# A change to a kernel

A Trainium2 kernel in Tile. Each change is traced through the code before it is run; then its result is given, and at the end why.

## The inputs

From the reference program:

~~~python
D_MODEL = 2048
BATCH = 1
SEQ = 256
DEPTH = 1
HEAD_DIM = 128
SB_HEADS = 8
DSA_HEADS = 8
IDX_HEADS = 16
IDX_DIM = 64
TOPK_MAX = 256
D_FF = 5632
CONV_WIDTH = 3
Q_BLOCK = 128
ROPE_THETA = 10000.0
NORM_EPS = 1e-6
N_MOD = 6
SB_WIDTH = SB_HEADS * HEAD_DIM
DSA_WIDTH = DSA_HEADS * HEAD_DIM
IDX_Q_WIDTH = IDX_HEADS * IDX_DIM
IN_SPLIT_SIZES = (SB_WIDTH, SB_WIDTH, SB_WIDTH, DSA_WIDTH, DSA_WIDTH, DSA_WIDTH,
                  IDX_Q_WIDTH, IDX_DIM, IDX_HEADS, D_MODEL, D_MODEL)
IN_WIDTH = 3 * SB_WIDTH + 3 * DSA_WIDTH + IDX_Q_WIDTH + IDX_DIM + IDX_HEADS + 2 * D_MODEL
N_META = 16
CONV_W = D_MODEL // 2
N_CONV_GROUPS = 16
CONV_K = 3
RWKV_W = D_MODEL // 2
HEAD_N = 64
N_RWKV_HEADS = RWKV_W // HEAD_N
DECAY_LORA = 96
AAA_LORA = 96
GATE_LORA = 256
FFN_K = 3
RMS_EPS = 1e-6
GN_EPS = 64e-5
DECAY_SCALE = math.exp(-0.5)
CONV_COLS = 3 * CONV_W
RWKV_COLS = 3 * RWKV_W + DECAY_LORA + AAA_LORA + GATE_LORA
IN_COLS = CONV_COLS + RWKV_COLS
def setup_inputs(seed=0):
    out = dict(first_inputs(seed))
    for name, value in second_inputs(seed + 1).items():
        if name != "x":
            out[name + "_2"] = value
    return out
def setup_inputs(seed=0):
    import zlib
    import numpy as np
    out = dict(_drawn_inputs(seed))
    spreads = {}
    factors = {'conv_b': 4.674,
     'w_decay_up_2': 8.0,
     'a_up_2': 3.4,
     'k_k_2': 8.0,
     'ln_x_w_2': 2.995,
     'ln_x_b_2': 7.735}
    for name, (base, spread) in spreads.items():
        noise = np.random.default_rng([zlib.crc32(name.encode()), seed]).standard_normal(out[name].shape)
        drawn = base * np.exp(spread * noise) if base else spread * noise
        out[name] = jnp.asarray(drawn.astype(out[name].dtype))
    for name, factor in factors.items():
        out[name] = (out[name] * factor).astype(out[name].dtype)
    return out
~~~

## The kernel

This version passes the check below. Parts that the changes do not touch are left out, as marked.

~~~python
import math
from collections import deque
from contextlib import ExitStack
import numpy as np
import concourse.bass as bass
import concourse.tile as tile
from concourse import mybir
F32 = mybir.dt.float32
F32R = mybir.dt.float32r
I32 = mybir.dt.int32
AF = mybir.ActivationFunctionType
ALU = mybir.AluOpType
PSUM = bass.MemoryType.PSUM
D = 2048
KT = 16
S = 256
NMETA = 16
T2 = S + NMETA
# ... lines 19 to 25 left out
NQ = 4
FQ = FT // NQ
EPS = 1e-6
GN_EPS = 64e-5
DECAY = math.exp(-0.5)
NEG = -1.0e30
MAGIC_RSQ = float(0x5F3759DF)
RAWB = 4
WB = 7
LEAD = 6
NA = 83
NP = 26
PAD = 48
NC = 5
CW = 64 * NC
NB = 8
NEX = 14
HOP = 2
NTD = 6
PEQ = ((2, 4, 6), (2, 4, 6), (2, 4, 6), (1, 3, 5))
SPE = 2
BUSY = 3
PY = 2
GY = 2
# ... lines 50 to 55 stand in the diff
    ("gpm", 16), ("cw2", 24), ("mu", 28), ("w0", 8), ("a0", 8), ("k_k", 8), ("k_a", 8), ("r_k", 8),
    ("ln_w", 8), ("ln_b", 8), ("gpost", 16), ("gpre", 16), ("cffn", 132), ("gpf", 16),
    ("invq", 1), ("invi", 1), ("sgn", 1), ("kmask", 1),
]
PC = {}
# ... lines 61 to 65 left out
CM_LIST = [
    ("ident", 128), ("ones", 128), ("tri", 128), ("past", 128), ("npast", 128), ("ncaus", 128), ("bones", 128),
    ("st", 64), ("sti", 64), ("id64", 64), ("m0", 64),
    ("l0", 64), ("l1", 64), ("l2", 64), ("l3", 64), ("l4", 64), ("l5", 64), ("scan", T2),
# ... lines 70 to 76 left out
def _const_masks():
# ... lines 78 to 83 left out
    put("ident", a == b)
# ... lines 85 to 92 left out
    put("sti", s <= t)
    put("id64", s == t)
    put("m0", (s // 2 == t // 2) & (s % 2 == 1) & (t % 2 == 0))
    for lv in range(6):
        m = 1 << lv
        put(f"l{lv}", (t // (2 * m) == s // (2 * m)) & ((t // m) % 2 == 1) & ((s // m) % 2 == 0))
    sc = np.ones(T2)
    sc[0] = 0
    sc[NMETA::64] = 0
# ... lines 102 to 108 stand in the diff
        self.epi = epi
        self.pre = pre
        self.nk = sum(c[1] for c in chunks)
# ... lines 112 to 118 stand in the diff
        self.dbg = dbg
        e = ctx.enter_context
        self.cp = e(tc.tile_pool(name="const", bufs=1))
        self.rp = e(tc.tile_pool(name="raw", bufs=RAWB))
        self.wp = e(tc.tile_pool(name="w", bufs=WB))
        self.apool = e(tc.tile_pool(name="act", bufs=NA))
        self.yp = e(tc.tile_pool(name="tiny", bufs=24))
        self.ctx = ctx
        self.phase = None
        self.h2d = e(tc.tile_pool(name="h2d", bufs=1, space=bass.MemoryType.DRAM)).tile([KT, 128, TH], F32, name="h2d")
        self.pg = e(tc.tile_pool(name="pg", bufs=4, space=PSUM))
        self.pm = e(tc.tile_pool(name="pm", bufs=4, space=PSUM))
        e(tc.manual_schedule())
        self.enter(0)
        self.first = {}
        self.fill = deque()
        self.epis = []
        self.ticks = 0
        self.nact = 3
        self.bg = None
        self.clock = 0
        self.busy = False
        self.ada_done = set()
    def enter(self, ph):
        if self.phase is not None:
# ... lines 144 to 146 left out
        if ph == 0:
            self.cpool = e(tc.tile_pool(name="first", bufs=8))
            self.capool = e(tc.tile_pool(name="facc", bufs=2))
        elif ph == 1:
            self.accp = e(tc.tile_pool(name="acc", bufs=1))
            self.adap = e(tc.tile_pool(name="ada", bufs=3))
            self.sub1 = e(ExitStack())
            e = self.sub1.enter_context
            self.sp = e(tc.tile_pool(name="sc", bufs=8))
            mp = e(tc.tile_pool(name="score", bufs=1))
            self.sscore = mp.tile([128, 384], F32, name="sscore")
            self.smask = mp.tile([128, 384], F32, name="smask")
        elif ph == 2:
            self.pp = e(tc.tile_pool(name="pair", bufs=NP))
            self.bp = e(tc.tile_pool(name="small", bufs=NB))
# ... lines 162 to 168 stand in the diff
    def p(self):
        return self.pp.tile([128, CW], F32, name="p", tag="p")
    def vp(self):
        return self.pp.tile([128, CW], F32, name="v", tag="v", bufs=4)
    def b(self):
        return self.bp.tile([128, 64], F32, name="b", tag="b")
    def a(self, dt=F32):
        return self.apool.tile([128, T2], dt, name="a", tag="a")
# ... lines 177 to 180 left out
    def mps(self):
        return self.pm.tile([128, 512], F32, name="m", tag="m")
# ... lines 183 to 188 left out
    def act(self, out, in_, f=AF.Copy, **kw):
        self.nc.scalar.activation(out, in_, f, **kw)
    def tt(self, out, a, b, op):
        self.nc.vector.tensor_tensor(out, a, b, op)
    def mul(self, out, a, b):
        self.tt(out, a, b, ALU.mult)
    def add(self, out, a, b):
        self.tt(out, a, b, ALU.add)
    def sub(self, out, a, b):
        self.tt(out, a, b, ALU.subtract)
    def ts(self, out, a, s1, s2=None, op0=ALU.mult, op1=ALU.add):
        if s2 is None:
            self.nc.vector.tensor_scalar(out, a, s1, None, op0)
        else:
            self.nc.vector.tensor_scalar(out, a, s1, s2, op0, op1)
    def stt(self, out, a, s, b, op0=ALU.mult, op1=ALU.add):
        self.nc.vector.scalar_tensor_tensor(out, a, s, b, op0, op1)
    def mm(self, out, l, r, start=True, stop=True):
        self.nc.tensor.matmul(out, l, r, start=start, stop=stop)
    def split(self, src, n, scale=None):
        hi, lo = self.a(F32R), self.a(F32R)
        if scale is None:
            self.act(hi[:, :n], src)
            self.sub(lo[:, :n], src, hi[:, :n].bitcast(F32))
        else:
            self.act(hi[:, :n], src, scale=scale)
            self.stt(lo[:, :n], src, scale, hi[:, :n].bitcast(F32), ALU.mult, ALU.subtract)
        return hi, lo
    def rsq(self, y, v, q, iters):
# ... lines 218 to 228 left out
        for _ in range(iters):
# ... lines 230 to 232 left out
    def rsq_steps(self, y, v, q):
        nv = self.nc.vector
        nv.tensor_scalar(q.bitcast(I32), v.bitcast(I32), 1, None, ALU.logical_shift_right)
        nv.tensor_scalar(y.bitcast(I32), q.bitcast(I32), -1.0, float(0x5F1FFFF9), ALU.mult, ALU.add)
        for c0, c1 in ((-0.703952253, 0.703952253 * 2.38924456), (-0.5, 1.5)):
            yield
# ... lines 239 to 258 stand in the diff
    def bg_step(self):
        if self.bg is not None:
            try:
                next(self.bg)
            except StopIteration:
                self.bg = None
    def bg_until(self, m):
        while m not in self.ada_done:
            self.bg_step()
    def later(self, g):
        it = [g, 0]
        self.fill.append(it)
        return it
    def soon(self, g, hop=HOP):
        self.epis.append([g, self.ticks + hop])
    def step_epis(self):
        self.ticks += 1
        live = []
        for it in self.epis:
            if it[1] <= self.ticks:
                try:
                    it[1] = self.ticks + (next(it[0]) or HOP)
                except StopIteration:
                    continue
            live.append(it)
        self.epis = live
    def force(self, d, k):
        while k not in d:
# ... lines 287 to 289 left out
    def advance(self):
        self.clock += 1
        self.step_epis()
        if self.clock % 7 % 2 == 0 and not self.busy:
            self.bg_step()
        n = 0
        for it in list(self.fill):
            if n >= self.nact:
                break
            n += 1
# ... lines 300 to 307 stand in the diff
        if gens is None:
            while self.fill or self.epis:
                self.advance()
            return
        gens = list(gens)
        while any(g in self.fill for g in gens):
            self.advance()
    def run(self, jobs):
        order = []
        i = 0
        while i < len(jobs):
            grp = [jobs[i]]
            while jobs[i].group is not None and i + len(grp) < len(jobs) and jobs[i + len(grp)].group == jobs[i].group:
                grp.append(jobs[i + len(grp)])
            i += len(grp)
            per = []
            for j in grp:
                sl, k = [], 0
                for ci, (_, nk) in enumerate(j.chunks):
                    for o in range(0, nk, 4):
                        n = min(4, nk - o)
                        sl.append((j, ci, o, k, n))
                        k += n
                per.append(sl)
            for r in range(max(len(p) for p in per)):
                for p in per:
                    if r < len(p):
                        order.append(p[r])
        chunks = []
        for j in jobs:
            for ci in range(len(j.chunks)):
                if j.group != "h1":
                    chunks.append((j, ci))
        left = {}
        for j, ci, o, k, n in order:
            key = k // 4 if j.group == "h1" else (id(j), ci)
            left[key] = left.get(key, 0) + 1
        raw, wt = {}, {}
        nc = self.nc
        st = {"dma": 0, "free": RAWB - KT // 4, "hi": 0, "split": 0}
        def pump_dma():
            while st["dma"] < len(chunks) and st["free"] > 0 and len(self.first) == KT // 4:
                j, ci = chunks[st["dma"]]
                ap, nk = j.chunks[ci]
                t = self.rp.tile([128, KT, 128], F32, name="raw", tag="raw")
                nc.sync.dma_start(t[:, :nk, :], ap)
                raw[id(j), ci] = t
                st["dma"] += 1
                st["free"] -= 1
        def pump_hi(upto):
            while st["hi"] < min(upto, len(order)):
                j, ci, o, k, n = order[st["hi"]]
                key = id(j), ci
                if j.group == "h1":
# ... lines 362 to 372 left out
        def pump_lo(upto):
            while st["split"] < min(upto, st["hi"]):
                j, ci, o, k, n = order[st["split"]]
                hi, r, key = wt[st["split"]]
                lo = self.wp.tile([128, 4, 128], F32R, name="wlo", tag="wlo")
                self.sub(lo[:, :n], r, hi[:, :n].bitcast(F32))
                wt[st["split"]] = (hi, lo)
                st["split"] += 1
                left[key] -= 1
                if left[key] == 0:
                    if j.group != "h1":
# ... lines 384 to 388 left out
        ps = {}
        for i, (j, ci, o, k, n) in enumerate(order):
            if j.group == "h1":
                j.need(k + n)
# ... lines 393 to 396 left out
            if id(j) not in ps:
                if j.pre is not None:
                    j.pre()
                ps[id(j)] = [self.pg.tile([128, 512], F32, name="g", tag="g") for _ in j.outs]
            if j.need is not None:
                j.need(min(j.nk, k + n + 4))
            hi, lo = wt.pop(i)
            for q in range(n):
                kk = k + q
# ... lines 406 to 417 stand in the diff
                self.mm(out, lo[:, q], mh, start=False, stop=(kk == a0 + n0 - 1))
            if k + n == j.nk:
                j.epi(*ps.pop(id(j)))
            self.advance()
    def load_consts(self):
# ... lines 423 to 426 left out
        self.ident, self.ones = self.cmm("ident"), self.cmm("ones")
        self.mod = self.cp.tile([128, 6, KT], F32, name="mod")
        ca = self.tiny(16)
        c0, _ = PC["c"]
        c = self.pc[:, c0:c0 + 16]
        self.act(ca, c, AF.Tanh, scale=0.5)
        self.csil = self.cp.tile([128, KT], F32, name="csil")
        self.stt(self.csil, ca, 1.0, c, ALU.add, ALU.mult)
        self.ts(self.csil, self.csil, 0.5)
        mu0, _ = PC["mu"]
        self.imu = self.cp.tile([128, 28], F32, name="imu")
        self.ts(self.imu, self.pc[:, mu0:mu0 + 28], -1.0, 1.0)
        self.hb = self.cp.tile([128, 16], F32, name="hb")
        w0, _ = PC["w0"]
        self.ts(self.hb, self.pc[:, w0:w0 + 16], 0.5)
        ka0, _ = PC["k_a"]
        self.ika = self.cp.tile([128, 8], F32, name="ika")
        self.ts(self.ika, self.pc[:, ka0:ka0 + 8], -1.0, 1.0)
    def load_x(self):
        self.x = [self.a() for _ in range(KT)]
        for i in range(KT):
            self.nc.sync.dma_start(self.x[i][:, :S], self.ap["xT"][i])
    def ada(self, m, plus_one=False):
# ... lines 450 to 453 left out
        def fetch(i):
# ... lines 455 to 457 left out
            q.append(r)
        for i in range(depth):
            fetch(i)
        for i in range(2 * KT):
            r = q.popleft()
            k, o = i // 2, (i % 2) * w
            for so in range(0, w, step):
                s, s2 = slice(o + so, o + so + step), slice(so, so + step)
                if k == 0:
                    self.ts(acc[:, s], r[:, s2], self.csil[:, 0:1])
# ... lines 468 to 473 left out
        for g in range(4):
            ps = self.mps()
# ... lines 476 to 481 left out
    def modcols(self, m, g, ps, plus_one):
        b0, _ = PC["b_ada"]
# ... lines 484 to 489 left out
    def accum(self, acc, q, n):
        if acc is not None:
            self.nc.gpsimd.tensor_tensor(q[:, :n], q[:, :n], acc[:, :n], ALU.add)
        return q
    def sumsq(self, acc, src, i, n, scale=None):
        q = self.a()
        if scale is None:
            self.act(q[:, :n], src, AF.Square)
# ... lines 498 to 503 left out
    def toksum(self, groups, tiles=(0, 128)):
        ps = self.mps()
# ... lines 506 to 513 left out
        ps = self.mps()
# ... lines 515 to 522 left out
    def rope_tables(self):
# ... lines 524 to 526 left out
        two = 2.0 * math.pi
# ... lines 528 to 591 left out
    def qi_epi(self, j):
        def epi(ps):
# ... lines 594 to 634 left out
    def v_epi(self, store, h):
        def epi(ps):
# ... lines 637 to 649 left out
    def sb_gen(self, h):
        scale = 128.0 ** -0.5
        while h not in self.va:
# ... lines 653 to 662 left out
        self.act(e, e, AF.Exp, scale=-1.0)
# ... lines 664 to 687 left out
        hi, lo = self.split(yp[:, :S], S)
        store[h] = (hi[:, :S], lo[:, :S])
    def dsa_gen(self, h):
        scale = 128.0 ** -0.5
        while h not in self.vb or self.g_idx in self.fill:
# ... lines 693 to 697 left out
        L = self.sc()
        self.stt(L, lp[:, :384], scale, self.smask)
        nm, sm, rs = self.tiny(), self.tiny(), self.tiny()
        segs = ((0, 128), (128, 384))
        for i, (lo, hi) in enumerate(segs):
            self.nc.vector.tensor_reduce(nm[:, i:i + 1], L[:, lo:hi], mybir.AxisListType.X, ALU.max, negate=True)
        yield 2
        for i, (lo, hi) in enumerate(segs):
            self.act(L[:, lo:hi], L[:, lo:hi], AF.Exp, bias=nm[:, i:i + 1], accum_out=sm[:, i:i + 1])
        self.nc.vector.reciprocal(rs[:, 0:2], sm[:, 0:2])
        for i, (lo, hi) in enumerate(segs):
# ... lines 709 to 718 left out
    def build_mixer(self):
# ... lines 720 to 725 left out
        def wj(epi, pre=None, group=None):
# ... lines 727 to 730 left out
        wj(self.kw_epi, group="h1")
# ... lines 732 to 736 left out
        def cp_epi(store, hh):
            def epi(ps):
# ... lines 739 to 742 left out
        def rp_epi(store, hh):
            def epi(ps):
# ... lines 745 to 771 left out
        for j in range(KT):
# ... lines 773 to 777 left out
            jobs.append(Job([(ap["w_a"][j], 8)], mva, S, wa_epi, pre=(lambda: self.drain(sbg)) if j == 0 else None))
        for j in range(KT):
# ... lines 780 to 786 left out
            jobs.append(Job([(ap["w_b"][j], 8)], mvb, S, wb_epi, pre=(lambda: self.drain(dsg)) if j == 0 else None))
# ... lines 788 to 790 left out
        def wo_pre():
# ... lines 792 to 796 left out
            g0, _ = PC["g_ffn"]
# ... lines 798 to 807 left out
        for j in range(KT):
            def epi(ps, j=j):
# ... lines 810 to 836 left out
    def build_ffn1(self):
# ... lines 838 to 865 left out
        hid = {}
        up, down = [], []
        for i in range(FT):
# ... lines 869 to 890 left out
            mv = lambda k: self.force(self.hx, k)
            up.append([Job([(ap["w_up"][2 * i], KT)], mv, SX, ea, pre=norm2 if i == 0 else None, group=g),
                       Job([(ap["w_up"][2 * i + 1], KT)], mv, SX, eb, group=g)])
        for q in range(NQ):
            dj = []
            for j in range(KT):
                def mv(k, q=q):
                    return self.force(hid, q * FQ + k)
                def epi(ps, j=j, q=q):
# ... lines 900 to 903 left out
                dj.append(Job([(ap["w_down"][q, j], FQ)], mv, S, epi,
                              pre=(lambda: self.bg_until(5)) if (q == 0 and j == 0) else None,
                              group="d1" if q == NQ - 1 and j < DG else None))
# ... lines 907 to 919 left out
        z, hi, lo, p, q = self.a(), self.a(F32R), self.a(F32R), self.a(), self.a()
# ... lines 921 to 930 left out
    def meta_prep(self):
# ... lines 932 to 935 left out
        a0, b0 = PC["g_final"][0], PC["gpm"][0]
# ... lines 937 to 952 left out
        ps = self.toksum([[self.s1], [self.s2]])
# ... lines 954 to 992 left out
    def shifted(self, ps, ci, pad=False, skip=0):
# ... lines 994 to 1008 left out
    def build_rwkv(self):
# ... lines 1010 to 1014 left out
        def wj(epi, pre=None, group=None, skip=0):
            mv = (lambda k: tuple(t[:, skip:T2] for t in mvn(k))) if skip else mvn
# ... lines 1017 to 1019 left out
        def lora_epi(i):
            def epi(ps):
                self.drain([self.g_fn])
                def g():
# ... lines 1024 to 1027 left out
                    elif i >= 2:
                        self.act(t, t, AF.Tanh, scale=0.5)
                        yield
                        self.ts(t, t, 1.0, None, ALU.add)
# ... lines 1032 to 1035 left out
                    self.sub(lo, t, hi.bitcast(F32))
                    lora[i] = (hi, lo)
                self.start_epi(g())
            return epi
# ... lines 1040 to 1042 left out
        for i in range(4):
            wj(lora_epi(i), pre=pre0 if i == 0 else None, group="n2", skip=SK if i >= 2 else 0)
        self.yr = {}
        self.pgens = []
        def pair_jobs(p):
            st = {}
            for nm, off in (("r", 0), ("k", 8), ("v", 16)):
                def epi(ps, st=st, nm=nm, ci=off + p):
                    def g():
                        st[nm] = yield from self.shifted(ps, ci, pad=(nm == "v"), skip=SK if nm == "r" else 0)
                    self.start_epi(g())
                wj(epi, skip=SK if nm == "r" else 0)
            def lepi(pd, pa, pgt, st=st, p=p):
                def g():
                    td, ta, g = self.a(), self.a(), self.a()
                    self.act(td, pd[:, :T2], AF.Tanh, scale=0.5, bias=self.hb[:, p:p + 1])
                    self.act(ta, pa[:, :T2], AF.Tanh, scale=0.5, bias=self.hb[:, 8 + p:9 + p])
                    self.act(g, pgt[:, :T2], scale=0.5)
                    yield
                    self.ts(td, td, -0.5 * DECAY, -0.5 * DECAY)
                    self.ts(ta, ta, 0.5, 0.5)
                    st["lw"], st["a"], st["g"] = td, ta, g
                self.start_epi(g())
                self.pgens.append(self.later(self.pair_gen(p, st)))
            jobs.append(Job([(ap["lora"][p], 4)], lambda k: self.force(lora, k), T2, lepi, outs=[(0, 1), (1, 1), (2, 2)]))
        def conv_jobs(i):
            st = {}
            def c_epi(ps, st=st):
                t = self.a()
                self.mul(t[:, SK:T2], ps[:, :T2 - SK], self.r2[:, SK:T2])
                self.mul(t[:, SK:T2], t[:, SK:T2], self.r2[:, SK:T2])
                st["c"] = t
            def h_epi(ps, st=st, i=i):
                def g():
                    t, u = self.a(), self.a()
                    self.mul(t[:, SK:T2], ps[:, :T2 - SK], st["c"][:, SK:T2])
                    w = [self.pcol("cw2", q * 8 + i) for q in range(3)]
                    yield
                    self.act(u[:, :TH], t[:, OFF:T2], scale=w[2])
                    yield
                    self.stt(u[:, :TH], t[:, OFF - 1:T2 - 1], w[1], u[:, :TH])
                    self.stt(u[:, :TH], t[:, OFF - 2:T2 - 2], w[0], u[:, :TH])
                    yield
                    self.mul(u[:, :TH], u[:, :TH], self.r2[:, OFF:T2])
                    st["u"] = u
                self.start_epi(g())
            def b_epi(ps, st=st, i=i):
                def g():
                    t = self.a()
                    self.act(t[:, :TH], ps[:, :TH])
                    yield
                    while "u" not in st:
                        yield
                    u = st["u"]
                    self.mul(u[:, :TH], u[:, :TH], t[:, :TH])
                    self.dump(f"yc{i}", u[:, :TH])
                    yield
                    hi, lo = self.a(F32R), self.a(F32R)
                    self.act(hi[:, :TH], u[:, :TH])
                    yield
                    self.sub(lo[:, :TH], u[:, :TH], hi[:, :TH].bitcast(F32))
                    self.yc[i] = (hi[:, :TH], lo[:, :TH])
                self.start_epi(g())
            wj(c_epi, skip=SK)
            wj(h_epi, skip=SK)
            wj(b_epi, skip=OFF)
        self.yc = {}
# ... lines 1110 to 1117 stand in the diff
        while len(st) < 6:
            yield
        r, k, v, lw, av, gv = (st.pop(n) for n in ("r", "k", "v", "lw", "a", "g"))
        bones = self.cmm("bones")
        W = slice(PAD, CW)
        def padded():
# ... lines 1124 to 1148 stand in the diff
        self.ts(av_[:, 0:1], kk[:, 0:1], -1.0)
        self.ts(av_[:, NMETA:T2:64], kk[:, NMETA:T2:64], -1.0)
        self.mul(bv, kk, av)
        self.mul(bv, bv, Pi)
        yield
        self.ts(av, av, self.pcol("k_a", p), self.ika[:, p:p + 1])
        self.mul(kp, k, av)
        self.mul(kt[:, W], kp, Pi)
        self.mul(rt[:, W], r, P)
        yield
# ... lines 1159 to 1165 stand in the diff
        def outer(ps, l, rr):
            for c, e in units:
                self.mm(ps[H[e], C[c]], l[H[e], C[c]], rr[H[e], C[c]])
        def mk(name, n=NC):
            return self.cmm(name)[:, None, :].to_broadcast([128, n, 64])
        def v3(t, c0=0):
# ... lines 1172 to 1189 stand in the diff
                for e in range(2):
# ... lines 1191 to 1203 stand in the diff
            T, TT, AB = self.p(), self.p(), self.p()
            R["TT"] = TT
            self.act(AB, pA[:, :CW])
            self.mul(v3(T), v3(pB), mk("m0"))
            self.add(v3(T), v3(T), mk("id64"))
            self.mul(v3(TT), v3(pA), mk("l0"))
# ... lines 1210 to 1220 stand in the diff
                X = self.p()
                self.act(X[:, w], px[:, w])
# ... lines 1223 to 1229 stand in the diff
                    for c, e in un:
                        self.mm(pn[H[e], C[c]], TT[H[e], C[c]], X[H[e], C[c]])
                    self.add(T[:, w], T[:, w], pn[:, w])
# ... lines 1233 to 1239 stand in the diff
            return C[c] if e == 0 else C[(c - 1) % NC]
# ... lines 1241 to 1246 stand in the diff
                    self.mm(ur[H[e], 0:64], at[H[e], C[c]], Sm[H[e], 0:64], stop=False)
                self.mm(ur[H[e], 0:64], AK[H[e], C[c]], vt[H[e], tc_(c, e)], start=Sm is None)
            RH = self.b()
            self.act(RH[:, 0:64], ur[:, 0:64])
# ... lines 1251 to 1263 stand in the diff
                if c < NC - 1:
                    self.mm(yps[h, 64:128], btt[h, tc_(c, e)], U[h, 0:64], stop=False)
                    self.mm(yps[h, 64:128], ktt[h, tc_(c, e)], vt[h, tc_(c, e)], start=False)
                if Sm is not None:
                    self.mm(yps[h, 0:64], Sm[h, 0:64], rt[h, C[c]], stop=False)
                self.mm(yps[h, 0:64], U[h, 0:64], RB[h, C[c]], start=Sm is None, stop=False)
                self.mm(yps[h, 0:64], vt[h, tc_(c, e)], RK[h, C[c]], start=False)
            if c < NC - 1:
                Sn = self.b()
                if Sm is not None:
                    self.stt(Sn[:, 0:64], yps[:, 64:128], pend[:, c:c + 1], Sp[:, 0:64])
# ... lines 1275 to 1294 stand in the diff
        self.mul(y, y, yy[:, :TH])
        self.ts(y, y, self.pcol("ln_w", p), self.pcol("ln_b", p))
        yield
        self.add(y, y, bonus[:, :TH])
        self.mul(y, y, gv[:, OFF:T2])
        yield
        hi, lo = self.a(F32R), self.a(F32R)
        self.act(hi[:, :TH], y)
        yield
        self.sub(lo[:, :TH], y, hi[:, :TH].bitcast(F32))
# ... lines 1305 to 1307 left out
    def build_out2(self):
# ... lines 1309 to 1311 left out
        st = {}
# ... lines 1313 to 1318 left out
        for j in range(KT):
# ... lines 1320 to 1325 left out
            jobs.append(Job([(ap["w_out_2"][j, :, 0:8], 8)], lambda k: self.force(self.yc, k), TH, epi1,
                            pre=self.load_h2 if j == 0 else None, group="o1" if j < DG else None))
        for j in range(KT):
            def epi(ps, j=j):
                def g():
# ... lines 1331 to 1337 left out
                    self.act(q2[:, :TH], m[:, :TH], AF.Square, scale=self.pcol("gpost", j))
                    self.act(m[:, :TH], m[:, :TH], scale=self.pcol("gpost", j))
# ... lines 1340 to 1348 left out
            jobs.append(Job([(ap["w_out_2"][j, :, 8:16], 8)], lambda k: self.yr[k], TH, epi,
                            pre=(lambda: self.drain(self.pgens)) if j == 0 else None))
        self.st2 = st
        return jobs
    def post_mix(self):
        st = self.st2
        tiles = (0, 128, TH - 128)
        def spread(y):
            ps = self.mps()
            for j in range(2):
                self.mm(ps[:, 128 * j:128 * j + 128], y[:, j:j + 1].to_broadcast([128, 128]), self.ident)
            self.mm(ps[:, S:TH], y[:, 2:3].to_broadcast([128, 128]), self.ident[:, 128 - HALO:128])
            return ps
        while len(self.hm) < KT:
            self.step_epis()
        v, q, r1 = self.tiny(), self.tiny(), self.tiny()
        self.ts(v[:, :3], self.toksum([st["mm"]], tiles), 1.0 / D, EPS)
# ... lines 1366 to 1369 left out
        def later():
# ... lines 1371 to 1380 left out
            self.ts(v[:, :3], t[:, :3], 1.0 / D, EPS)
# ... lines 1382 to 1389 left out
        def first(j):
# ... lines 1391 to 1399 left out
            self.act(hi[:, :TH], h[:, :TH], scale=self.pcol("gpre", j))
            mid[j] = hi
        def need(k):
            while len(self.n3) < k:
# ... lines 1404 to 1409 left out
        self.need3 = need
    def build_ffn2(self):
        ap = self.ap
        self.n3 = {}
        hid = {}
        def pre():
# ... lines 1416 to 1418 left out
        for i in range(FT):
            st = {}
            def eg(ps, st=st, i=i):
                self.drain([self.g_r2])
                def g():
# ... lines 1424 to 1427 left out
                    self.act(t[:, :S], u[:, 2:TH], scale=w[2])
# ... lines 1429 to 1432 left out
                    yield from self.silu2(st, t, S)
                self.start_epi(g())
            def eu(ps, st=st, i=i):
                def g():
                    u = self.a()
                    self.mul(u[:, :S], ps[:, :S], self.rb2[:, HALO:TH])
                    yield
                    while "a" not in st:
                        yield
# ... lines 1442 to 1452 stand in the diff
            up.append([Job([(ap["w_gu_2"][2 * i], KT)], lambda k: self.n3[k], TH, eg,
                           pre=pre if i == 0 else None, group=g, need=nd),
                       Job([(ap["w_gu_2"][2 * i + 1], KT)],
                           lambda k: tuple(t[:, HALO:TH] for t in self.n3[k]), S, eu, group=g, need=nd)])
        self.f = {}
        for q in range(NQ):
            dj = []
            for j in range(KT):
                def epi(ps, j=j, q=q):
                    if q == 0:
                        self.f[j] = self.a()
# ... lines 1464 to 1470 stand in the diff
                        self.act(self.f[j][:, :S], self.f[j][:, :S], scale=self.pcol("gpf", j))
                        if j == KT - 1:
                            self.fs.append(z)
# ... lines 1474 to 1480 stand in the diff
        self.dump("h3", [t[:, :TH] for t in self.h2])
        self.enter(4)
        rps = self.bcast(self.rstat(self.fs))
        r = self.a()
# ... lines 1485 to 1497 left out
    def start(self):
        nc = self.nc
        self.load_consts()
        chunks = {}
        seq = [(g, kq, m) for g in range(4) for kq in range(8) for m in (1, 0)]
        pos = [0]
        def fetch():
# ... lines 1505 to 1509 left out
            src = self.ap["w_ada"][256 * kq:256 * kq + 256, m * D + 512 * g:m * D + 512 * g + 512]
            nc.sync.dma_start(t, src.rearrange("(k p) c -> p k c", p=128))
            chunks[g, kq, m] = t
            if (kq, m) == (7, 0):
                t = self.rp.tile([128, KT, 128], F32, name="raw", tag="raw")
                src = self.ap["w_in"][0:4, :, 4 * g:4 * g + 4, :].rearrange("n p k c -> p n k c")
                nc.sync.dma_start(t.rearrange("p (n k) c -> p n k c", k=4), src)
                self.first[g] = t
        for _ in range(4):
# ... lines 1519 to 1523 left out
        src = self.ap["positions"]
        nc.sync.dma_start(self.p32[:, :S], bass.AP(tensor=src.tensor, offset=src.offset, ap=[[0, 128], [1, S]]))
        for _ in range(4):
            fetch()
        cb = self.cpool.tile([128, 128 * len(PEK)], F32, name="cb", tag="cb", bufs=1)
# ... lines 1529 to 1531 left out
        gm = self.cp.tile([128, KT], F32, name="gm", tag="gm", bufs=2)
        g0, _ = PC["g_mix"]
        h = self.h
        def xnorm():
            pa, pb = self.mps(), self.mps()
# ... lines 1537 to 1548 left out
            self.ts(v[:, 0:1], pa[:, 0:1], 1.0 / D, EPS)
            self.ts(v[:, 1:2], pb[:, 0:1], 1.0 / D, EPS)
# ... lines 1551 to 1556 left out
        side = self.chain(xnorm(), self.rope_tables())
# ... lines 1558 to 1588 left out
        def finish(g):
# ... lines 1590 to 1593 left out
            ts, his = {}, {}
# ... lines 1595 to 1620 left out
        st = steps()
        def need(k):
# ... lines 1623 to 1629 left out
    def bg_chain(self):
        while len(self.h) < KT:
            yield
        for _ in range(5):
# ... lines 1634 to 1637 left out
        yield from self.ada(3)
        yield from self.ada(5, True)
    def chain(self, *gens):
        for g in gens:
            yield from g
    def all(self, upto=99):
# ... lines 1644 to 1654 left out
        next(r)
        self.bg = self.bg_chain()
        for _ in r:
# ... lines 1658 to 1661 left out
_W = {
    "w_in": (89, 128, KT, 128), "w_ada": (D, 6 * D), "w_a": (KT, 128, 8, 128), "w_b": (KT, 128, 8, 128),
    "w_o": (KT, 128, KT, 128), "w_up": (2 * FT, 128, KT, 128), "w_down": (NQ, KT, 128, FQ, 128),
    "w_in_2": (52, 128, KT, 128), "lora": (8, 128, 4, 128), "w_out_2": (KT, 128, KT, 128),
    "w_gu_2": (2 * FT, 128, KT, 128), "w_down_2": (NQ, KT, 128, FQ, 128),
}
def _blocks(w, order=None):
    k, n = w.shape
    b = w.reshape(k // 128, 128, n // 128, 128).transpose(2, 1, 0, 3)
    if order is not None:
        b = b[order]
# ... lines 1673 to 1680 left out
def layout(inp):
# ... lines 1682 to 1694 left out
    cols = [kw, qi]
    for h in range(NH):
        for s in range(3):
            cols.append(w[:, o[s] + 128 * h:o[s] + 128 * h + 128])
    for h in range(NH):
        for s in range(3, 6):
            cols.append(w[:, o[s] + 128 * h:o[s] + 128 * h + 128])
    for s in (9, 10):
        for j in range(KT):
            cols.append(w[:, o[s] + 128 * j:o[s] + 128 * j + 128])
    out["w_in"] = _blocks(np.concatenate(cols, 1))
# ... lines 1706 to 1711 left out
    def down(a):
        return np.ascontiguousarray(a.reshape(NQ, FQ, 128, KT, 128).transpose(0, 3, 2, 1, 4))
    out["w_down"] = down(g["w_down"][0])
    w2 = g["w_in_2"]
    rw = w2[:, 3072:]
    cols = [_padcols(rw[:, 3072:3168], 128), _padcols(rw[:, 3168:3264], 128), rw[:, 3264:3392], rw[:, 3392:3520]]
    def conv(i):
        for s in (1, 2, 0):
            cols.append(w2[:, 1024 * s + 128 * i:1024 * s + 128 * i + 128])
# ... lines 1721 to 1729 stand in the diff
    out["w_out_2"] = _blocks(g["w_out_2"])
    out["w_gu_2"] = _blocks(g["w_gate_up_2"], inter)
    out["w_down_2"] = down(g["w_down_2"])
    pc = np.zeros((128, NPC), np.float32)
# ... lines 1734 to 1748 left out
    for n, k in (("w0", "w0_2"), ("a0", "a0_2"), ("k_k", "k_k_2"), ("k_a", "k_a_2"), ("ln_w", "ln_x_w_2"),
# ... lines 1750 to 1764 left out
def kernel(**inputs):
    import concourse.bacc as _bacc
    from concourse.bass_utils import run_bass_kernel_spmd as _run
# ... lines 1768 to 1770 left out
    for name, a in arrays.items():
        ap[name] = nc.dram_tensor(name, a.shape, mybir.dt.from_np(a.dtype), kind="ExternalInput").ap()
    ap["yT"] = nc.dram_tensor("yT", (KT, 128, S), F32, kind="ExternalOutput").ap()
# ... lines 1774 to 1778 left out
~~~

## The check

Each version is built for the chip and then run in the instruction-level simulator with its race detector on. The run must end, and the outputs must be finite and agree with the reference within bounds. A version can fail by a data race, a semaphore race, a deadlock, NaN or inf, wrong values, a read of memory that it has not written, or a refusal by the build. The simulator fills memory that was never written with NaN and refuses most reads of bytes that still belong to an earlier tile. Tile gives a tile its slot at its first write; tiles of one tag take their slots in the order in which the code first writes them, while other ready work may be reordered; a deadlock over slots is found when the kernel is built. The race detector takes semaphore waits and drains, with what follows from them, as order. Queue order serves between TensorE's matmuls and transposes, except in the row-tile case below; on another engine it does not order a compute instruction's write after an earlier compute instruction's read, whatever the distance. It also counts as data races, when nothing orders them, two engines on one PSUM bank and 32-partition quadrant, reads included; two matmuls from different row tiles of one tiling mode into one bank and quadrant; and two Pool instructions in which different Q7 cores both read or both write the same 16 partitions, the cores being counted from each operand's start partition. A wait on an engine's compute instruction covers its earlier compute instructions. Most reads of SBUF or PSUM bytes last written under another tensor's name are refused, padding included.

## Change 1, to the kernel above

~~~diff
--- before.py
+++ after.py
@@ -50,6 +50,11 @@
 UY = 1
 DG = 3
 SPS = 2
+BP = 2
+CS = 1
+SD = 12
+BURST = "burst"
+FULL = "full"
 PEK = sorted(set(sum(PEQ, ())))
 PC_LIST = [
     ("c", 16), ("g_mix", 16), ("g_ffn", 16), ("g_final", 16), ("b_ada", 96), ("conv_w", 264), ("conv_b", 88),
@@ -102,7 +107,7 @@
     put("scan", sc[None, :])
     return out
 class Job:
-    def __init__(self, chunks, mv, n, epi, pre=None, outs=None, group=None, need=None, both=False):
+    def __init__(self, chunks, mv, n, epi, pre=None, outs=None, group=None, need=None):
         self.chunks = chunks
         self.mv = mv
         self.n = n
@@ -112,7 +117,6 @@
         self.outs = outs or [(0, self.nk)]
         self.group = group
         self.need = need
-        self.both = both
 class Builder:
     def __init__(self, nc, tc, ctx, ap, dbg=None):
         self.nc, self.tc, self.ap = nc, tc, ap
@@ -162,7 +166,7 @@
         elif ph == 4:
             self.op = e(tc.tile_pool(name="out", bufs=KT // 2))
         else:
-            self.hp = e(tc.tile_pool(name="hid", bufs=14))
+            self.hp = e(tc.tile_pool(name="hid", bufs=28))
     def enter_sub(self):
         self.sub1.close()
         self.exp = self.phase.enter_context(self.tc.tile_pool(name="ex", bufs=NEX))
@@ -239,20 +243,25 @@
             self.mul(q, y, y)
             self.stt(q, q, c0, v, ALU.mult, ALU.mult)
             self.stt(y, q, c1, y, ALU.add, ALU.mult)
+    def when(self, w):
+        if w in (BURST, FULL):
+            t = self.clock + 1
+            while (t % BP == 0) != (w == BURST):
+                t += 1
+            return t
+        return self.clock + (w or 1)
     def par(self, *gens):
         live = [[g, 0] for g in gens]
-        t = 0
         while live:
             for it in list(live):
-                if it[1] > t:
+                if it[1] > self.clock:
                     continue
                 try:
-                    it[1] = t + (next(it[0]) or 1)
+                    it[1] = self.when(next(it[0]))
                 except StopIteration:
                     live.remove(it)
-            t += 1
             if live:
-                yield
+                yield min(t for _, t in live) - self.clock
     def dump(self, name, t):
         if self.dbg is not None:
             self.dbg(name, t)
@@ -300,8 +309,7 @@
             if it[1] > self.clock:
                 continue
             try:
-                w = next(it[0])
-                it[1] = self.clock + (w or 1)
+                it[1] = self.when(next(it[0]))
             except StopIteration:
                 self.fill.remove(it)
     def drain(self, gens=None):
@@ -406,12 +414,6 @@
                 oi = next(x for x, (a0, n0) in enumerate(j.outs) if a0 <= kk < a0 + n0)
                 a0, n0 = j.outs[oi]
                 out = ps[id(j)][oi][:, :j.n]
-                if j.both:
-                    m = j.mv(kk)
-                    two = ps[id(j)][oi][:, :2 * j.n].rearrange("p (a n) -> p a n", a=2)
-                    self.mm(two, hi[:, q], m, start=(kk == a0), stop=False)
-                    self.mm(out, lo[:, q], m[:, 0], start=False, stop=(kk == a0 + n0 - 1))
-                    continue
                 mh, ml = j.mv(kk)
                 self.mm(out, hi[:, q], mh, start=(kk == a0), stop=False)
                 self.mm(out, hi[:, q], ml, start=False, stop=False)
@@ -1110,8 +1112,10 @@
         pair_jobs(0)
         for p in range(1, 8):
             pair_jobs(p)
-            conv_jobs(p - 1)
-        conv_jobs(7)
+            if p >= CS:
+                conv_jobs(p - CS)
+        for i in range(8 - CS, 8):
+            conv_jobs(i)
         return jobs
     def pair_gen(self, p, st):
         nc = self.nc
@@ -1124,25 +1128,25 @@
             t = self.p()
             nc.gpsimd.memset(t[:, 0:PAD], 0.0)
             return t
-        kkr, sq, L = self.p(), self.p(), self.p()
+        kkr, sq, L = self.a(), self.a(), self.a()
         self.ts(kkr[:, :T2], k, self.pcol("k_k", p))
         self.act(sq[:, :T2], kkr[:, :T2], AF.Square)
         nc.vector.tensor_tensor_scan(L[:, :T2], self.cmm("scan"), lw, 0.0, ALU.mult, ALU.add)
         yield
-        P, Pi = self.p(), self.p()
+        P, Pi = self.a(), self.a()
         self.act(P[:, :T2], L[:, :T2], AF.Exp)
         self.act(Pi[:, :T2], L[:, :T2], AF.Exp, scale=-1.0)
         P, Pi = P[:, :T2], Pi[:, :T2]
-        yield
+        yield FULL
         ss = self.mps()
         self.mm(ss[:, :T2], bones, sq[:, :T2])
-        vv, q, y = (self.p()[:, :T2] for _ in range(3))
+        vv, q, y = (self.a()[:, :T2] for _ in range(3))
         self.ts(vv, ss[:, :T2], 1e-24, None, ALU.max)
         yield from self.rsq_steps(y, vv, q)
         kk = y
         self.mul(kk, kkr[:, :T2], y)
         yield
-        at, bt, kt, rt, kp = padded(), padded(), padded(), padded(), self.p()
+        at, bt, kt, rt, kp = padded(), padded(), padded(), padded(), self.a()
         kp = kp[:, :T2]
         av_, bv = at[:, W], bt[:, W]
         self.stt(av_[:, 1:T2], kk[:, 1:T2], -1.0, P[:, 0:T2 - 1], ALU.mult, ALU.mult)
@@ -1159,7 +1163,6 @@
         self.stt(kp, r, self.pcol("r_k", p), kp, ALU.mult, ALU.mult)
         pend = self.tiny(8)
         nc.vector.tensor_copy(pend[:, 0:NC], P[:, NMETA - 1:T2:64])
-        yield PY
         units = [(c, e) for c in range(NC) for e in range(2)]
         H = [slice(0, 64), slice(64, 128)]
         C = [slice(64 * c, 64 * c + 64) for c in range(NC)]
@@ -1172,18 +1175,21 @@
             return t[:, 64 * c0:CW].rearrange("p (u n) -> p u n", n=64)
         R = {}
         def side():
-            for nm, l, rr, m in (("AK", kt, at, "st"), ("RB", bt, rt, "sti"), ("RK", kt, rt, "sti")):
+            yield SD
+            order = (("v", v, "AK", kt, at, "st"), ("b", bt, "RB", bt, rt, "sti"), ("k", kt, "RK", kt, rt, "sti"))
+            for nm, src, on, l, rr, m in order:
+                yield BURST
                 pq = self.mps()
                 outer(pq, l, rr)
-                R[nm] = self.p()
-                self.mul(v3(R[nm]), v3(pq), mk(m))
-                yield
-            for nm, src in (("v", v), ("b", bt), ("k", kt)):
+                R[on] = self.p()
+                self.mul(v3(R[on]), v3(pq), mk(m))
+                ends = self.bp.tile([128, 128], F32, name="e", tag="e", bufs=3)
+                self.act(ends.rearrange("p (u n) -> p u n", n=64), src.rearrange("p (u n) -> p u n", n=64)[:, ::1 - NC])
+                yield FULL
                 p0, p1 = self.mps(), self.mps()
                 for c in range(NC - 1):
                     nc.tensor.transpose(p0[:, 128 * c:128 * c + 128], src[:, 64 * c:64 * c + 128], self.ident)
-                nc.tensor.transpose(p1[0:64, 0:128], src[:, C[NC - 1]], self.ident)
-                self.mm(p1[H[1], 64:128], src[H[1], C[0]], self.ident[H[1], H[1]])
+                nc.tensor.transpose(p1[:, 0:128], ends, self.ident)
                 o = R[nm] = self.p()
                 n4 = 64 * (NC - 1)
                 p03 = p0.rearrange("p (u n) -> p u n", n=128)
@@ -1191,13 +1197,13 @@
                     self.act(o[H[e], 0:n4].rearrange("p (u n) -> p u n", n=64), p03[H[e], :, H[e]])
                 nc.vector.tensor_copy(o[H[0], n4:CW], p1[H[0], 0:64])
                 nc.vector.tensor_copy(o[H[1], n4:CW], p1[H[1], 64:128])
-                yield
+            yield FULL
             bs = self.mps()
             self.mm(bs[:, :T2], bones, kp)
-            bonus = R["bonus"] = self.p()
+            bonus = R["bonus"] = self.a()
             self.mul(bonus[:, :TH], bs[:, OFF:T2], v[:, PAD + OFF:CW])
-            yield
         def inverse():
+            yield BURST
             pA, pB = self.mps(), self.mps()
             outer(pA, bt, at)
             outer(pB, at, bt)
@@ -1210,11 +1216,12 @@
             self.add(v3(TT), v3(TT), mk("id64"))
             AL = self.p()
             self.mul(v3(AL), v3(AB), mk("l1"))
-            yield 3
+            yield
             for lv in range(1, 6):
                 c0 = 0 if lv < 4 else 1
                 un = [u for u in units if u[0] >= c0]
                 w = slice(64 * c0, CW)
+                yield BURST
                 px = self.mps()
                 for c, e in un:
                     self.mm(px[H[e], C[c]], AL[H[e], C[c]], T[H[e], C[c]])
@@ -1223,7 +1230,7 @@
                 if lv < 5:
                     AL = self.p()
                     self.mul(v3(AL, c0), v3(AB, c0), mk(f"l{lv + 1}", NC - c0))
-                yield
+                yield BURST
                 pm = self.mps()
                 if lv < 5:
                     pn = self.mps()
@@ -1233,7 +1240,6 @@
                 for c, e in un:
                     self.mm(pm[H[e], C[c]], X[H[e], C[c]], TT[H[e], C[c]])
                 self.add(TT[:, w], TT[:, w], pm[:, w])
-                yield
         yield from self.par(inverse(), side())
         bonus, AK, RB, RK, vt, btt, ktt, TT = (R[n] for n in ("bonus", "AK", "RB", "RK", "v", "b", "k", "TT"))
         def tc_(c, e):
@@ -1241,6 +1247,7 @@
         y = self.p()
         Sm = Sp = None
         for c in range(NC):
+            yield BURST
             ur = self.mps()
             for e in range(2):
                 if Sm is not None:
@@ -1251,13 +1258,13 @@
             if Sm is not None and c < NC - 1:
                 Sp = self.b()
                 self.act(Sp[:, 0:64], Sm[:, 0:64], scale=pend[:, c:c + 1])
-            yield
+            yield BURST
             uq = self.mps()
             for e in range(2):
                 self.mm(uq[H[e], 0:64], TT[H[e], C[c]], RH[H[e], 0:64])
             U = self.b()
             self.act(U[:, 0:64], uq[:, 0:64])
-            yield UY
+            yield BURST
             yps = self.mps()
             for e in range(2):
                 h = H[e]
@@ -1275,20 +1282,19 @@
                 else:
                     self.ts(Sn[:, 0:64], yps[:, 64:128], pend[:, c:c + 1])
                 Sm = Sn
-            yield
             self.act(y[:, C[c]], yps[:, 0:64])
-            yield
+        yield FULL
         y = y[:, PAD + OFF:CW]
         mp = self.mps()
         self.mm(mp[:, :TH], bones, y)
         self.stt(y, mp[:, :TH], -1.0 / 64, y)
         yield
-        sq = self.p()
+        sq = self.a()
         self.act(sq[:, :TH], y, AF.Square)
-        yield 2
+        yield FULL
         vp = self.mps()
         self.mm(vp[:, :TH], bones, sq[:, :TH])
-        vv, q, yy = self.p(), self.p(), self.p()
+        vv, q, yy = self.a(), self.a(), self.a()
         self.ts(vv[:, :TH], vp[:, :TH], 1.0 / 64, GN_EPS)
         yield from self.rsq_steps(yy[:, :TH], vv[:, :TH], q[:, :TH])
         yield
@@ -1442,11 +1448,12 @@
                     t = st["a"]
                     self.stt(t[:, :S], t[:, :S], 0.5, u[:, :S], ALU.mult, ALU.mult)
                     yield
-                    h = self.hp.tile([128, 2, S], F32R, name="h", tag="h")
-                    self.act(h[:, 0], t[:, :S])
-                    yield
-                    self.sub(h[:, 1], t[:, :S], h[:, 0].bitcast(F32))
-                    hid[i] = h
+                    hi = self.hp.tile([128, S], F32R, name="h", tag="h")
+                    lo = self.hp.tile([128, S], F32R, name="h", tag="h")
+                    self.act(hi, t[:, :S])
+                    yield
+                    self.sub(lo, t[:, :S], hi.bitcast(F32))
+                    hid[i] = (hi, lo)
                 self.start_epi(g())
             g = "h3" if i < 2 else None
             nd = (lambda k: self.need3(k)) if i < 2 else None
@@ -1464,7 +1471,6 @@
                         self.act(self.f[j][:, :S], ps[:, :S])
                     else:
                         self.add(self.f[j][:, :S], self.f[j][:, :S], ps[:, :S])
-                    self.add(self.f[j][:, :S], self.f[j][:, :S], ps[:, S:2 * S])
                     if q == NQ - 1:
                         z = self.a()
                         self.act(z[:, :S], self.f[j][:, :S], AF.Square)
@@ -1474,7 +1480,7 @@
                         else:
                             self.fs = [self.accum(self.fs[0] if j else None, z, S)]
                 dj.append(Job([(ap["w_down_2"][q, j], FQ)], lambda k, q=q: self.force(hid, q * FQ + k), S, epi,
-                              group="d2" if q == NQ - 1 and j < DG else None, both=True))
+                              group="d2" if q == NQ - 1 and j < DG else None))
             down.append(dj)
         return self.quarters(up, down)
     def finish(self):
@@ -1721,9 +1727,10 @@
     for p in range(8):
         for s in range(3):
             cols.append(rw[:, 1024 * s + 128 * p:1024 * s + 128 * p + 128])
-        if p:
-            conv(p - 1)
-    conv(7)
+        if p >= CS:
+            conv(p - CS)
+    for i in range(8 - CS, 8):
+        conv(i)
     out["w_in_2"] = _blocks(np.concatenate(cols, 1))
     lo = np.stack([_padrows(g["w_decay_up_2"], 128), _padrows(g["a_up_2"], 128), g["g_up_2"][:128], g["g_up_2"][128:]], 0)
     out["lora"] = np.ascontiguousarray(lo.reshape(4, 128, 8, 128).transpose(2, 1, 0, 3))
~~~

### Trace

1. The diff, hunk by hunk.
 - Constants: BP=2, CS=1, SD=12 and the marker strings BURST and FULL.
 - `Job` and `run`: the `both` path goes.
 - Pool `hid`: 14 buffers become 28.
 - `when`, `par` and `advance`: tick arithmetic for the generators.
 - Conv order: `CS` in `build_rwkv` and in `layout`.
 - `pair_gen` prologue: kkr, sq, L, P, Pi, vv, q, y and kp move from tag `p` (320 columns) to tag `a` (272 columns).
 - `side`: new order, a new tile `ends` (tag `e`, 3 buffers), one full transpose into `p1`; `bonus` moves to `a`.
 - `inverse` and the chunk loop: the yields change. Tail: sq, vv, q, yy move to `a`.
 - FFN2: `h` is split into `hi` and `lo`; the second-half add in the epilogue goes.

2. Does `when` terminate, and can a string reach something that adds it to a number? With BP=2, BURST takes the next even tick and FULL the next odd one, each one or two ticks ahead. `pair_gen` is registered with `self.later(self.pair_gen(p, st))`, so it is stepped from `fill` in `advance`, through `it[1] = self.when(next(it[0]))`. The strings inside `par` are consumed by `par`, which yields an integer. Every entry left live has a time above `self.clock`: either just set by `when`, or skipped because it was larger. So `min(...) - self.clock` is at least 1. `drain` calls `advance`, which increments the clock, so waiting generators wake up. Whether `par` has another caller is in omitted lines.

3. Conv order. For p=0, `0 >= 1` is false; p=1..7 give conv 0..6; the tail `range(7, 8)` gives conv 7. That is the old order, in both the job list and the weight layout.

4. FFN2. Formerly one matmul took 2S columns, and the epilogue added `ps[:, S:2 * S]`. Now `mh, ml = j.mv(kk)` receives `hid[i] = (hi, lo)`, each [128, 256]; three matmuls accumulate into `out = ps[:, :256]`. The first has `start=(kk == a0)`, and the remaining two add in the same columns. The removed add was the only printed reader of the second half, so hi·mh + hi·ml + lo·mh remains. `lo` comes from `self.sub(lo, t[:, :S], hi.bitcast(F32))` before publication in `hid`.

5. Slots of `h`: 28 tiles of 1024 bytes equal 14 of 2048, 28672 bytes either way. FQ = 44/4 = 11, given by FT and NQ where w_down's 5632 rows are 44 blocks. A quarter therefore holds 22 tiles, leaving room for three more pairs, the same look-ahead as 14 − 11. No capacity is lost.

6. `ends`. `src.rearrange(...)[:, ::1 - NC]` is `::-4` on five units: units 4 then 0. So `ends[:, 0:64]` is C[4] and `ends[:, 64:128]` is C[0]. All source columns exist: `padded()` memsets 0:48 and W is written by the products for bt and kt. For v, the old code already transposed all 320 columns. After the transpose, `p1` rows 0:64 hold C[4] and rows 64:128 hold C[0]. `o[H[0], n4:CW]` reads `p1[H[0], 0:64]`: C[4], head 0. `o[H[1], n4:CW]` reads `p1[H[1], 64:128]`: C[0], head 1. `tc_(0, 1)` is C[4], exactly where that block is expected. The main four transposes put C[c+1] for head 1 at column block c, also as `tc_` expects.

7. Is the reversed operand legal? It steps −256 elements along the free dimension, two counts, within the row; the partition dimension is untouched. The Trainium skill, on SBUF, reports a VectorE read stepping backwards, and describes an operand as a start address with step/count pairs. A ScalarE backward read is not listed as measured, and the slicer's treatment of a negative step is not printed. This remains a build risk without evidence against it.

8. The transpose takes F32 `ends` and F32 `self.ident`, writing a [128,128] region of one bank. The old pair of smaller matmuls from differing row positions disappears; no row-tile conflict is added.

9. PSUM `m`, four buffers. Could a tile stay live across a yield while three pairs run? `ss` is read by `ts(vv, ...)` before the next yield; `pq` by `mul`; `p0` and `p1` by the copies; pA and pB, px, pm and pn before theirs. `yps` used to be read after a yield and is now read at once. At most two tiles are held at a time.

10. Tag `p`, 26 buffers. One pair lasts about 70 ticks: prologue 9, `par` to about 31, chunks 5×6=30 to about 61, tail 9. Jobs give a pair 13 ticks and a conv 12, so pairs start about 25 apart, the first two 13 apart. In `par` a pair peaks near 14 (at, bt, kt, rt, six R tiles and T, TT, AB, AL, X, less those already finished); in the chunk loop it holds 10. Chunks plus `par` is about 24 or 25; chunks, chunks and four padded tiles give 24. SD=12 delays `side`, which helps the 13-tick pair. It fits, narrowly.

11. Tag `b`, eight buffers: a pair at `Sn` holds Sm, Sp, U, Sn (4) and a paused one at most 3, so two make 7. Three in the loop would need starts within 30 ticks, but the first three span 38. Tag `e`: one live per pair, never more than three pairs active.

12. Tag `a`, 83 buffers, is where load went up. Near pair 7: 32 normalised halves, yc about 12, yr about 10, two older pairs about 4, the new prologue about 11 (L and lw dead by then), conv temporaries about 6, and a few more: about 78. Earlier, the 8 lora tiles are live as well, while yc and yr hold fewer. At the end, yc 14 and yr 12 meet tail temporaries, among others. It closes by the estimate, though several holders are in omitted lines.

13. SBUF growth is 3×512 = 1536 bytes in `small`. The printed large pools come to 90304 + 32768 + 28672 + 38400 + 3584 = 193728 bytes, and printed constants to roughly 12000, under about 212,800. The unseen rest cannot be summed.

14. New names: every `a` tile is written over the columns it is read on (`:T2` or `:TH`, both within 272), and `bonus` is written on `:TH` before its read.

15. Weighing: no wrong value, unwritten read or unordered access was found. The riskiest new access is the reversed read into `ends`, closed for values by the copies to `o` matching `tc_`. Behind it stand slot pressure on `a` (a deadlock) and refusal of the negative slice. The forecast is that this version passes.

Verdict before the run: it passes the check (chance of passing: 75 in 100).

### Result

The version deadlocked.

~~~text
DeadlockException: Deadlock detected!
Tile raw_23826 (needed by I-23827, InstDMACopy from kernel.py::361) is waiting for a slot of tag 'raw' (without tag= or offset=, a tile's tag is its name) of pool 'raw' (bufs=4); all of that tag's slots are held by raw_23190, raw_23334, raw_23525, raw_23685.
Tile p_23822 (needed by I-23823, InstTensorTensor from kernel.py::196) is waiting for a slot of tag 'p' (without tag= or offset=, a tile's tag is its name) of pool 'pair' (bufs=26); all of that tag's slots are held by p_22219, p_22225, p_22345, p_22667, p_22673, p_22754, p_22786, p_22835, p_22862, p_22897, p_22949, p_22994, p_23105, p_23328, p_23367, p_23424, p_23452, p_23515, p_23551, p_23669, p_23671, p_23673, p_23675, p_23814, p_23815, p_23816.
If the tiles on a line above must be live at the same time, raise bufs= for their tag or give some of them another tag.
  line 1781, in kernel: with tile.TileContext(nc) as tc, ExitStack() as ctx:
~~~

## Trying a fix

The `p` line names the fault: all 26 slots are held, and `p_23822` fits a third pair's first `AL`. Let E be the tick at which a pair enters `par`. `inverse` takes `T, TT, AB` at E+2; the chunk loop ends at E+52. With `CS = 1` no conv separates pairs 0 and 1, so pair 2's E comes about 38 ticks after pair 0's. Then pair 0 holds 10, pair 1 holds 9 before `y`, and pair 2 holds four padded tiles (`p_23669` to `p_23675`) plus `p_23814` to `p_23816`: 26. Step 10 missed this overlap. The added `yield BURST` lines, in loop and inverse, lengthened the lives. The raw tile likely waits behind it. Pairs two apart need 50 ticks, so a conv must follow pair 0; more slots would spend uncertain SBUF.

~~~diff
--- before.py
+++ after.py
@@ -52,5 +52,5 @@
 SPS = 2
 BP = 2
-CS = 1
+CS = 0
 SD = 12
 BURST = "burst"
@@ -1110,6 +1110,5 @@
             wj(b_epi, skip=OFF)
         self.yc = {}
-        pair_jobs(0)
-        for p in range(1, 8):
+        for p in range(8):
             pair_jobs(p)
             if p >= CS:
~~~

Jobs and weight layout both become pair p, conv p. Pairs two apart are then 50 ticks apart: the older pair, stepped first, frees its chunk tiles at E+52, exactly before the newer takes `T`. Tag `p` should peak near 24 of 26. The risk is tag `a`: conv results arrive one conv earlier, adding two tiles and reaching about 80 of 83, with left-out holders uncounted. A hidden refusal or race after the deadlock also remains possible. Chance of passing: 72 in 100.

The patched version passed the check.

The run confirms that the reordered jobs and weight layout cure the deadlock in the check; the patched version was not run on a chip. The peaks on `p` and `a` stay estimates. The patch gives up the one-pair lag of `CS = 1`. "a conv must follow pair 0" is too strong: a wait in `pair_gen` until the older pair leaves its loop could also lower the sum. That the raw tile waits behind `p` was an inference.

## Why change 1 failed

The deciding rule is that a first write waits while every slot of its tag is held, and the build stops when no holder can be released without work that itself waits behind that write. Before the change the chunk loop took about 20 ticks against 30 and `inverse` about 13 against 22, so the first pair had likely left its loop before the third reached `AL`. The start order of the pairs was the same then.

On a chip. The build stops while the instructions are being ordered, so no program exists and nothing reaches a chip.

The trace in hindsight. Step 10 went wrong: "Chunks plus `par` is about 24 or 25; chunks, chunks and four padded tiles give 24", and then "It fits, narrowly." It assumed that the third pair meets two looping pairs only while it holds its padded tiles.

Its own ticks say otherwise. With starts at about 0, 13 and 38, the third pair reaches `AL` near tick 49, while the first loops until about 61 and the second until about 74. That pairing comes to 27 or 28, above 26.

The yields and the tile calls are printed and show this. Step 15 looked for a deadlock on `a`, where the message shows `p`. The patched version changes the starts, which step 10 had listed but not combined with every phase.

To carry over. When a change spaces out the yields of generators that share one tag, list every phase pairing at the new start times, including two old generators in their long loop with a third in its early allocation, and compare each sum with `bufs`.
